# A change to a kernel

A Trainium2 kernel in Tile for eight cores. Each change is traced through the code before it is run; then its result is given, and at the end why.

## The inputs

From the reference program:

~~~python
D_MODEL = 1024
BATCH = 1
SEQ = 1024
DEPTH = 1
ATTN_HEADS = 8
HEAD_DIM = 64
KV_GROUPS = 2
HEADS_PER_GROUP = ATTN_HEADS // KV_GROUPS
ATTN_DIM = ATTN_HEADS * HEAD_DIM
KV_DIM = KV_GROUPS * HEAD_DIM
N_NSA_BRANCHES = 3
CMP_BLOCK = 32
CMP_STRIDE = 16
CMP_HIDDEN = 2 * HEAD_DIM
SLC_BLOCK = 64
N_SELECT = 16
WINDOW = 512
Q_BLOCK = 64
FORCE_BONUS = 1000.0
RWKV_HEADS = 8
RWKV_HEAD_DIM = 64
RWKV_DIM = RWKV_HEADS * RWKV_HEAD_DIM
W_LORA = 64
A_LORA = 64
G_LORA = 128
RWKV_MIX_DIM = 3 * RWKV_DIM + W_LORA + A_LORA + G_LORA
N_BRANCHES = 2
D_FF = 4 * D_MODEL
NSA_DIM = ATTN_DIM + 6 * KV_DIM + N_NSA_BRANCHES * ATTN_HEADS
PROJ_DIM = NSA_DIM + RWKV_MIX_DIM + N_BRANCHES * D_MODEL
RMS_EPS = 1e-6
GN_EPS = 64e-5
NEG_INF = -1e30
kernel_name = "nsa_rwkv7_gated_hybrid"
~~~

The reference program's inputs, by name, type and shape, before any split over the cores:

~~~text
x: bfloat16 [1, 1024, 1024]
mix_norm: bfloat16 [1, 1024]
w_in: bfloat16 [1, 1024, 5144]
q_gain: bfloat16 [1, 64]
k_gain: bfloat16 [1, 3, 64]
cmp_pos: bfloat16 [1, 2, 32, 64]
cmp_w1: bfloat16 [1, 2, 2048, 128]
cmp_w2: bfloat16 [1, 2, 128, 64]
w_attn_branch: bfloat16 [1, 512, 1024]
tok_mix: bfloat16 [1, 1792]
w0: bfloat16 [1, 512]
w_lora_up: bfloat16 [1, 64, 512]
a0: bfloat16 [1, 512]
a_lora_up: bfloat16 [1, 64, 512]
g_lora_up: bfloat16 [1, 128, 512]
k_k: bfloat16 [1, 512]
k_a: bfloat16 [1, 512]
r_k: bfloat16 [1, 8, 64]
ln_x_w: bfloat16 [1, 512]
ln_x_b: bfloat16 [1, 512]
w_rwkv_branch: bfloat16 [1, 512, 1024]
w_out: bfloat16 [1, 1024, 1024]
ffn_norm: bfloat16 [1, 1024]
w_ffn_up: bfloat16 [1, 1024, 4096]
w_ffn_down: bfloat16 [1, 4096, 1024]
~~~

## The kernel

This version passes the check below.

~~~python
import contextlib
import math
import ml_dtypes
import numpy as np
import concourse.bass as bass
from concourse import mybir
ALL = ("core_a", "core_b", "hbm")
F32 = mybir.dt.float32
BF16 = mybir.dt.bfloat16
F16 = mybir.dt.float16
ACT = mybir.ActivationFunctionType
ALU = mybir.AluOpType
AX = mybir.AxisListType
GROUP = [list(range(8))]
NEG = -1.0e30
DECAY = math.exp(-0.5)
SMALL_M = -1.0e7
def input_shard_spec():
    return {
        "x": (None, ALL, None),
        "w_lora_up": (None, None, ALL),
        "a_lora_up": (None, None, ALL),
        "g_lora_up": (None, None, ALL),
        "w0": (None, ALL),
        "a0": (None, ALL),
        "k_k": (None, ALL),
        "k_a": (None, ALL),
        "ln_x_w": (None, ALL),
        "ln_x_b": (None, ALL),
        "r_k": (None, ALL, None),
    }
def _constants():
    i = np.arange(128)
    t, s = np.meshgrid(i, i)
    row, col = s, t
    c = {}
    c["ident"] = np.eye(128)
    c["diag_qk"] = np.where(col <= row, 0.0, NEG)
    c["edge_qk"] = np.where(col > row, 0.0, NEG)
    c["diag_kq"] = np.where(row <= col, 0.0, NEG)
    c["edge_kq"] = np.where(row > col, 0.0, NEG)
    a = np.zeros((128, 2, 128))
    a[:, 0] = row < col
    a[:, 1] = row <= col
    c["amask"] = a.reshape(128, 256)
    m0 = (row // 2 == col // 2) & (row > col)
    c["level0"] = m0.T.astype(float)
    lv = np.zeros((128, 6, 64))
    for l in range(1, 7):
        b = 1 << l
        m = (row // (2 * b) == col // (2 * b)) & (row // b > col // b)
        lv[:, l - 1] = m.reshape(128, 64 // b, 2, b)[:, :, 0].reshape(128, 64)
    c["levels"] = lv.reshape(128, 384)
    blk = np.zeros((128, 128))
    blk[:64, :64] = 1
    blk[64:, 64:] = 1
    c["blockones"] = blk
    c["centre"] = np.eye(128) - blk / 64
    n = np.arange(64)
    q = np.arange(1024)
    ok = (16 * n[None, :] + 31 <= q[:, None]) & (n[None, :] < 63)
    m = np.where(ok, 0.0, NEG)
    c["cmp_qk"] = m.reshape(8, 128, 64).transpose(1, 0, 2).reshape(128, 512)
    e2 = np.zeros((128, 64))
    e2[:64] = np.eye(64)
    e2[64:] = np.eye(64)
    c["eye64"] = e2
    names = ["ident", "blockones"] + [k for k in c if k not in ("ident", "blockones")]
    off, o = {}, 0
    for k in names:
        off[k] = (o, c[k].shape[1])
        o += c[k].shape[1]
    return np.concatenate([c[k] for k in names], 1).astype(ml_dtypes.bfloat16), off
def kernel(tc, ins, outs):
    nc = tc.nc
    out = outs[0]
    PE, V, A, G, SY = nc.tensor, nc.vector, nc.scalar, nc.gpsimd, nc.sync
    def mm(o, l, r, start=True, stop=True):
        return PE.matmul(o, lhsT=l, rhs=r, start=start, stop=stop, skip_group_check=True)
    pid = nc.partition_id()
    cdata, coff = _constants()
    ctab = nc.inline_tensor(cdata, name="ctab")
    st = contextlib.ExitStack()
    with st:
        cp = st.enter_context(tc.tile_pool(name="cp", bufs=1))
        bg = st.enter_context(tc.tile_pool(name="bg", bufs=4))
        ps2 = st.enter_context(tc.tile_pool(name="ps2", bufs=2, space=bass.MemoryType.PSUM))
        ps1 = st.enter_context(tc.tile_pool(name="ps1", bufs=3, space=bass.MemoryType.PSUM))
        pso = st.enter_context(tc.tile_pool(name="pso", bufs=1, space=bass.MemoryType.PSUM))
        wks = contextlib.ExitStack()
        wk = wks.enter_context(tc.tile_pool(name="wk", bufs=1))
        def PO(shape, dt=F32):
            return pso.tile(shape, dt, tag="po", name="po")
        NOSYNC = mybir.DependencyInfo(mybir.DependencyClass.NoSync, mybir.DependencyReason.DATA)
        tabs = [[], []]
        def tab(n, inst):
            if n:
                for e in tabs[0]:
                    tc.add_manual_dep(inst.ins, e.ins.name, NOSYNC, reason="table order")
            else:
                tabs[0].append(inst)
            return inst
        def P1(shape, dt=F32):
            return ps1.tile(shape, dt, tag="p1", name="p1")
        def P2(shape, dt=F32):
            return ps2.tile(shape, dt, tag="p2", name="p2")
        def T(name, shape, dt, pool=None):
            return (pool or cp).tile(shape, dt, name=name)
        A.preload_act_table_set("abs_reciprocal_sqrt_and_small")
        w_in = ins["w_in"][0]
        ph1 = contextlib.ExitStack()
        phL = contextlib.ExitStack()
        pL = phL.enter_context(tc.tile_pool(name="phL", bufs=1, side="right"))
        p1p = ph1.enter_context(tc.tile_pool(name="ph1", bufs=1))
        xo = T("xo", [128, 1024], BF16)
        SY.dma_start(out=xo[:], in_=ins["x"][0])
        mnb = T("mnb", [128, 8], BF16)
        A.dma_start(out=mnb[:], in_=ins["mix_norm"][0].rearrange("(k p) -> p k", p=128))
        cst = T("cst", [128, cdata.shape[1]], BF16)
        A.dma_start(out=cst[:, 0:256], in_=ctab[:, 0:256])
        lw = T("lw", [128, 64], BF16)
        A.dma_start(out=lw[0:64, :], in_=ins["w_lora_up"][0])
        A.dma_start(out=lw[64:128, :], in_=ins["a_lora_up"][0])
        lg = T("lg", [128, 64], BF16)
        A.dma_start(out=lg[:], in_=ins["g_lora_up"][0])
        def C(k):
            o, n = coff[k]
            return cst[:, o:o + n]
        mkt = T("mkt", [1, 8], F32)
        marks = []
        SYNC = mybir.DependencyInfo(mybir.DependencyClass.Sync, mybir.DependencyReason.DATA)
        def mark():
            trig = [i for i in nc.cur_bb.bb.instructions if "HostgenTrigger" in type(i).__name__ or "HostgenTrigger" in str(i)][-1]
            with tc.issue_after(trig):
                m = G.memset(mkt[:, len(marks):len(marks) + 1], 0.0)
            marks.append(m)
        def hold(dma):
            tc.add_manual_dep(dma.ins, marks[-1].ins.name, SYNC, reason="after the exchange")
        wv = w_in.rearrange("(kt p) c -> p kt c", p=128)
        wL = p1p.tile([128, 8, 256], BF16, name="wL", tag="wL")
        SY.dma_start(out=wL[:], in_=wv[:, :, 2840:3096])
        wR = p1p.tile([128, 8, 256], BF16, name="wR", tag="wR")
        for j in (1, 0, 2):
            SY.dma_start(out=wR[:, :, 64 * j:64 * j + 64], in_=wv[:, :, bass.ds(pid * 64 + 1304 + 512 * j, 64)])
        SY.dma_start(out=wR[:, :, 192:256], in_=wv[:, :, bass.ds(pid * 64, 64)])
        def col(ap):
            return ap.rearrange("(p o) -> p o", o=1)
        lo64 = slice(0, 64)
        NV = 40
        vb = T("vb", [128, NV], BF16)
        vf = T("vf", [128, NV], F32)
        w2 = T("w2", [128, 2, 64], BF16)
        pos = T("pos", [32, 2, 64], BF16)
        rows = T("rows", [128, 3, 64], BF16)
        mnf = T("mnf", [128, 8], F32)
        epst = T("epst", [128, 4], F32)
        V.memset(epst[:, 0:1], 1e-6)
        V.memset(epst[:, 1:2], -0.5)
        V.memset(epst[:, 2:3], 8.0 * math.log(2.0))
        V.tensor_copy(out=mnf[:], in_=mnb[:])
        q3 = [T("q%d" % b, [128, 1024], F16) for b in range(3)]
        ksT = T("ksT", [128, 1024], F16)
        kwT = T("kwT", [128, 1024], F16)
        kcT = T("kcT", [128, 64], F16)
        mu = ins["tok_mix"][0]
        SY.dma_start(out=vb[lo64, 22:24], in_=ins["k_gain"][0, 1:3].rearrange("a c -> c a"))
        SY.dma_start(out=vb[64:128, 21:22], in_=col(ins["q_gain"][0]))
        SY.dma_start(out=vb[lo64, 16:19], in_=mu[0:1536].rearrange("(j c) -> c j", c=512)[bass.ds(pid * 64, 64), :])
        def vec(j, r=slice(0, 128)):
            return vf[r, j:j + 1]
        def rsqrt(o, i):
            G.tensor_tensor(out=o, in0=i, in1=epst[0:i.shape[0], 1:2].to_broadcast(list(i.shape)), op=ALU.pow)
        identh = T("identh", [128, 128], F16)
        V.tensor_copy(out=identh[:], in_=C("ident"))
        onesh = T("onesh", [128, 128], F16)
        ssq = T("ssq", [128, 2], F32)
        scr = p1p.tile([128, 1024], BF16, name="scr", tag="scr")
        A.activation(scr[:], xo[:], ACT.Square, accum_out=ssq[:, 0:1])
        ssq_ = tab(0, A.activation(ssq[:, 1:2], ssq[:, 0:1], ACT.Abs_reciprocal_sqrt, scale=1.0 / 1024, bias=epst[:, 0:1]))
        with tc.issue_after(ssq_.ins):
            ld = A.dma_start
            ld(out=vb[:, 19:21], in_=mu[1536:1792].rearrange("(k p) -> p k", p=128))
            for j, k in enumerate(["w0", "a0", "k_k", "k_a"]):
                ld(out=vb[lo64, 24 + j:25 + j], in_=col(ins[k][0]))
            ld(out=vb[lo64, 28:29], in_=col(ins["r_k"][0].flatten()))
        dg = T("dg", [128, 128], F16, p1p)
        V.tensor_scalar(out=dg[:], in0=C("ident"), scalar1=ssq[:, 1:2], scalar2=None, op0=ALU.mult)
        uo = [T("uo%d" % h, [128, 4, 128], F16, p1p) for h in range(2)]
        wKV = p1p.tile([128, 8, 768], BF16, name="wKV", tag="wKV")
        sqk_ = T("sqk_", [128, 256], F16, p1p)
        rsk = T("rsk", [128, 256], F32, p1p)
        gk = T("gk", [128, 2, 3, 128], F16, pL)
        lo_ = T("lo_", [128, 2, 128], F16, p1p)
        kvR = T("kvR", [128, 8, 2, 3, 128], F16, pL)
        w1 = T("w1", [128, 32, 128], BF16, pL)
        wG = T("wG", [128, 8, 260], BF16, pL)
        uT = [T("uT%d" % h, [128, 8, 4, 128], F16, pL) for h in range(2)]
        for h in range(2):
            pt = P1([128, 4, 128])
            for k in range(4):
                mm(pt[:, k, :], xo[:, (4 * h + k) * 128:(4 * h + k + 1) * 128], dg[:])
            uo_ = V.tensor_tensor(out=uo[h][:], in0=pt[:], in1=mnf[:, 4 * h:4 * h + 4].unsqueeze(2).to_broadcast([128, 4, 128]), op=ALU.mult)
            with tc.collective(replica_groups=GROUP, shared_outs=[uT[h][:]], sems=1, stream="u%d" % h) as cc:
                (rv,) = cc.sems
                cc.remote_dma_broadcast_einops(uT[h][:], uo[h][:], remote_sem=rv, repeat="R p k t -> S p R k t")
                cc.wait_inc(rv, 16, acquire=[uT[h][:]])
        with tc.issue_after(uo_.ins):
            gv = nc.vector.partition_id() // 4
            gvt = T("gvt", [1, 1], F32)
            V.tensor_copy(out=gvt[:], in_=epst[0:1, bass.ds(gv, 1)])
            V.tensor_copy(out=onesh[:], in_=C("blockones"))
            hi64 = slice(64, 128)
            for t_ in (ksT, kwT, *q3):
                V.memset(t_[hi64, :], 0.0)
            V.memset(kcT[:], 0.0)
            for t_ in (ksT, kwT, kcT):
                V.memset(t_[64:66, :], 256.0)
        lor = T("lor", [128, 2, 1026], F16, p1p)
        G.memset(lor[:, :, 0:2], 0.0)
        pl = P1([128, 2, 128])
        for j in range(2):
            for kt in range(8):
                mm(pl[:, j, :], wL[:, kt, 128 * j:128 * j + 128], uo[kt // 4][:, kt % 4, :], kt == 0, kt == 7)
        A.activation(lo_[:], pl[:], ACT.Copy)
        lview = lor[:, :, 2:1026].rearrange("p j (r t) -> p j r t", t=128)
        with tc.collective(replica_groups=GROUP, shared_outs=[lview], sems=1, stream="l") as cc:
            (rv,) = cc.sems
            cc.remote_dma_broadcast_einops(lview, lo_[:], remote_sem=rv, repeat="R p j t -> S p j R t")
            cc.wait_inc(rv, 16, acquire=[lview])
        mark()
        with tc.issue_after(uo_.ins):
            V.tensor_copy(out=vb[64:128, 16:19], in_=vb[0:64, 16:19])
            V.tensor_copy(out=vb[64:128, 24:29], in_=vb[0:64, 24:29])
            V.tensor_copy(out=vb[64:128, 22:24], in_=vb[0:64, 22:24])
            V.tensor_copy(out=vf[:, 16:21], in_=vb[:, 16:21])
            V.tensor_copy(out=vf[:, 24:29], in_=vb[:, 24:29])
            V.tensor_copy(out=vf[:, 22:24], in_=vb[:, 22:24])
            V.tensor_scalar(out=vf[:, 29:34], in0=vb[:, 16:21], scalar1=-1.0, scalar2=1.0, op0=ALU.mult, op1=ALU.add)
            V.tensor_scalar(out=vf[:, 34:36], in0=vb[:, 24:26], scalar1=0.5, scalar2=None, op0=ALU.mult)
            V.tensor_scalar(out=vf[:, 36:37], in0=vb[:, 27:28], scalar1=0.5, scalar2=None, op0=ALU.mult)
            V.tensor_scalar(out=vf[:, 37:38], in0=vb[:, 27:28], scalar1=-0.5, scalar2=1.0, op0=ALU.mult, op1=ALU.add)
            V.tensor_scalar(out=vf[64:128, 38:39], in0=vb[64:128, 21:22], scalar1=0.125, scalar2=None, op0=ALU.mult)
        hold(SY.dma_start(out=wKV[:], in_=wv[:, :, 512:1280]))
        for d, n, o in [(0, 128, pid * 128 + 3096), (128, 128, pid * 128 + 4120), (256, 3, pid * 3 + 1280)]:
            hold(SY.dma_start(out=wG[:, :, d:d + n], in_=wv[:, :, bass.ds(o, n)]))
        hold(SY.dma_start(out=vb[:, 8:16], in_=ins["ffn_norm"][0].rearrange("(k p) -> p k", p=128)))
        hold(SY.dma_start(out=cst[:, 256:], in_=ctab[:, 256:]))
        hold(SY.dma_start(out=w2[:], in_=ins["cmp_w2"][0].rearrange("c h d -> h c d")))
        hold(SY.dma_start(out=pos[:], in_=ins["cmp_pos"][0].rearrange("c j d -> j c d")))
        hold(SY.dma_start(out=rows[:, 0, :], in_=ins["k_gain"][0, 0].partition_broadcast(128)))
        hold(SY.dma_start(out=rows[:, 1, :], in_=ins["ln_x_w"][0].partition_broadcast(128)))
        hold(SY.dma_start(out=rows[:, 2, :], in_=ins["ln_x_b"][0].partition_broadcast(128)))
        for c in range(2):
            hold(SY.dma_start(out=w1[64 * c:64 * c + 64], in_=ins["cmp_w1"][0, c].rearrange("(j d) h -> d j h", d=64)))
        pw = P1([128, 512])
        for _ in range(13):
            mm(pw[:], onesh[:], uo[1][:])
        def proj(c0):
            p = P2([128, 1024])
            for kh in range(2):
                for h in range(2):
                    for kt in range(4 * kh, 4 * kh + 4):
                        mm(p[:, 512 * h:512 * h + 512], wR[:, kt, c0:c0 + 128],
                           uT[kh][:, 4 * h:4 * h + 4, kt % 4, :], kt == 0, kt == 7)
            return p
        psh = {}
        for nm in ("r", "k", "v"):
            psh[nm] = T("sh_" + nm, [128, 514], F16, p1p)
        mix = {}
        def mixup(j, nm):
            s = psh[nm]
            G.memset(s[0:64, 0:2], 0.0)
            V.tensor_copy(out=s[64:128, 1:2], in_=s[0:64, 513:514])
            m = T("m_" + nm, [128, 512], F16, wk)
            V.tensor_scalar(out=m[:], in0=s[:, 2:514], scalar1=vec(29 + j), scalar2=None, op0=ALU.mult)
            V.scalar_tensor_tensor(out=m[:], in0=s[:, 1:513], scalar=vec(16 + j), in1=m[:], op0=ALU.mult, op1=ALU.add)
            mix[nm] = m
        p0 = proj(0)
        def evac(nm, p, r):
            for h in range(2):
                A.activation(psh[nm][64 * h:64 * h + 64, 2:514], p[r, 512 * h:512 * h + 512], ACT.Copy)
        evac("k", p0, slice(64, 128))
        mixup(1, "k")
        sq = T("sqk", [128, 512], BF16, wk)
        A.activation(sq[:], mix["k"][:], ACT.Square, scale=vec(26))
        pk = P1([128, 512])
        mm(pk[:], C("blockones"), sq[:])
        rn = T("rn", [128, 512], F32, wk)
        V.tensor_scalar(out=rn[:], in0=pk[:], scalar1=1e-24, scalar2=None, op0=ALU.max)
        tab(0, A.activation(rn[:], rn[:], ACT.Abs_reciprocal_sqrt))
        lm = []
        def lomix(j):
            m = T("ml%d" % j, [128, 1024], F16, wk)
            V.tensor_scalar(out=m[:], in0=lor[:, j, 2:1026], scalar1=vec(32 + j), scalar2=None, op0=ALU.mult)
            V.scalar_tensor_tensor(out=m[:], in0=lor[:, j, 1:1025], scalar=vec(19 + j), in1=m[:], op0=ALU.mult, op1=ALU.add)
            lm.append(m)
        lomix(0)
        p = proj(128)
        w5 = wKV[:].rearrange("p k (a v g c) -> p k a v g c", a=3, v=2, g=2)
        pk4 = P1([128, 4, 128])
        for a_, o in enumerate((256, 512, 0, 128)):
            for kt in range(8):
                mm(pk4[:, a_, :], wKV[:, kt, o:o + 128], uo[kt // 4][:, kt % 4, :], kt == 0, kt == 7)
        rq = slice(64, 128)
        sq = p1p.tile([128, 1024], F16, name="sqq", tag="scr")
        A.activation(sq[rq, :], p[rq, :], ACT.Square, scale=0.125)
        rs_t = p1p.tile([128, 1024], F32, name="rs_t", tag="wL")
        for h in range(2):
            pm = P1([128, 512])
            mm(pm[rq, :], onesh[rq, rq], sq[rq, 512 * h:512 * h + 512])
            tab(0, A.activation(rs_t[rq, 512 * h:512 * h + 512], pm[rq, :], ACT.Abs_reciprocal_sqrt, bias=epst[rq, 0:1]))
        A.activation(sqk_[:], pk4[:, 0:2].rearrange("p g t -> p (g t)"), ACT.Square, scale=0.125)
        pm = P1([128, 256])
        mm(pm[:], onesh[:], sqk_[:])
        tab(0, A.activation(rsk[:], pm[:], ACT.Abs_reciprocal_sqrt, bias=epst[:, 0:1]))
        pvv = P1([128, 2, 2, 64])
        for kt in range(8):
            mm(pvv[:], uo[kt // 4][:, kt % 4, :], w5[:, kt, 1:3, 1, :, :], kt == 0, kt == 7)
        tab(1, A.activation(lm[0][0:64, :], lm[0][0:64, :], ACT.Tanh))
        za, aa = T("zw", [128, 512], F32, wk), T("za", [128, 512], F16, wk)
        for j, dst in enumerate((za, aa)):
            pz = P1([128, 512])
            r = slice(64 * j, 64 * j + 64)
            for h in range(2):
                mm(pz[64 * h:64 * h + 64, :], lw[r, :], lm[0][r, 512 * h:512 * h + 512])
            tab(1, A.activation(dst[:], pz[:], ACT.Tanh, scale=0.5, bias=vec(34 + j)))
        for a_ in range(2):
            ra = slice(64 * a_, 64 * a_ + 64)
            for g in range(2):
                rg = slice(64 * g, 64 * g + 64)
                V.scalar_tensor_tensor(out=gk[ra, g, 0, :], in0=pk4[rg, a_, :], scalar=vec(22 + a_, rg),
                                       in1=rsk[rg, 128 * a_:128 * a_ + 128], op0=ALU.mult, op1=ALU.mult)
                V.tensor_copy(out=gk[ra, g, 1, :], in_=pk4[rg, 2 + a_, :])
        for a_ in range(2):
            V.tensor_copy(out=gk[:, :, 2, 64 * a_:64 * a_ + 64], in_=pvv[:, a_])
        with tc.collective(replica_groups=GROUP, shared_outs=[kvR[:]], sems=1, stream="k") as cc:
            (rv,) = cc.sems
            cc.remote_dma_broadcast_einops(kvR[:], gk[:], remote_sem=rv, repeat="R p g a t -> S p R g a t")
            cc.wait_inc(rv, 16, acquire=[kvR[:]])
        evac("r", p0, slice(0, 64))
        mixup(0, "r")
        evac("v", p, slice(0, 64))
        mixup(2, "v")
        vt = T("vt", [128, 8, 2, 65], F16)
        kv = T("kv", [128, 1024], F16, wk)
        G.memset(vt[:, :, :, 64:65], 1.0)
        own = lambda r, a_: kvR[r, :, bass.ds(gv, 1), a_, :].squeeze(2)
        t8 = lambda ap: ap.rearrange("p (r t) -> p r t", t=128)
        rkv_sel = []
        rkv_sel.append(lambda: V.tensor_copy(out=t8(kv[:]), in_=own(slice(0, 128), 1)))
        rkv_sel.append(lambda: V.tensor_copy(out=t8(ksT[0:64, :]), in_=own(slice(0, 64), 0)))
        rkv_sel.append(lambda: V.tensor_copy(out=t8(kwT[0:64, :]), in_=own(slice(64, 128), 0)))
        rkv_sel.append(lambda: V.tensor_copy(out=vt[:, :, :, 0:64], in_=own(slice(0, 128), 2).rearrange("p r (a c) -> p r a c", a=2)))
        ldc = wk.tile([128, 4, 129], F32, name="ldc", tag="d1")
        V.memset(ldc[:, :, 0:1], 0.0)
        v3 = lambda t: t[:].rearrange("p (a b) -> p a b", a=4)
        f2 = lambda t: t[:].rearrange("p a b -> p (a b)")
        V.tensor_scalar(out=ldc[:, :, 1:129], in0=v3(za), scalar1=-0.5 * DECAY, scalar2=-0.5 * DECAY, op0=ALU.mult, op1=ALU.add)
        cm = wk.tile([128, 4, 129], F32, name="cm", tag="d0")
        V.memset(cm[:], 1.0)
        V.memset(cm[:, :, 0:1], 0.0)
        L = wk.tile([128, 4, 129], F32, name="L", tag="d2")
        anc_s = V.tensor_tensor_scan(out=f2(L), data0=f2(cm), data1=f2(ldc), initial=0.0, op0=ALU.mult, op1=ALU.add)
        lmid = T("lmid", [128, 4, 1], F32, wk)
        V.tensor_copy(out=lmid[:], in_=L[:, :, 64:65])
        V.tensor_tensor(out=L[:], in0=L[:], in1=lmid[:].to_broadcast([128, 4, 129]), op=ALU.subtract)
        Ep, En = wk.tile([128, 4, 129], F32, name="Ep", tag="d0"), wk.tile([128, 4, 129], F32, name="En", tag="d1")[:, :, 0:128]
        tab(1, A.activation(Ep[:], L[:], ACT.Exp))
        tab(1, A.activation(En, L[:, :, 1:129], ACT.Exp, scale=-1.0))
        lomix(1)
        V.scalar_tensor_tensor(out=q3[0][0:64, :], in0=p[rq, :], scalar=vec(38, rq),
                               in1=rs_t[rq, :], op0=ALU.mult, op1=ALU.mult)
        for b in (1, 2):
            G.tensor_copy(out=q3[b][0:64, :], in_=q3[0][0:64, :])
        fc = T("fc", [128, 4], F32, wk)
        lm2 = T("lm2", [128, 4], F32, wk)
        V.memset(lm2[:], 0.0)
        V.tensor_copy(out=lm2[:, 0:3], in_=lmid[:, 1:4, 0])
        V.tensor_copy(out=lm2[0:64, 3:4], in_=lmid[64:128, 0, :])
        V.tensor_tensor(out=fc[:], in0=lm2[:], in1=L[:, :, 128], op=ALU.add)
        anc_a = tab(1, A.activation(fc[:], fc[:], ACT.Exp))
        gts = T("gts", [128, 8, 3], F32)
        sgs = T("sgs", [128, 8, 2, 128], F16, pL)
        def gate(b):
            p = P2([128, 8, 128])
            for h in range(2):
                hs4 = slice(4 * h, 4 * h + 4)
                for kt in range(8):
                    mm(p[:, hs4, :], wG[:, kt, 128 * b:128 * b + 128], uT[kt // 4][:, hs4, kt % 4, :], kt == 0, kt == 7)
                tab(1, A.activation(sgs[:, hs4, b, :], p[:, hs4, :], ACT.Tanh, scale=0.5))
        gate(0)
        gate(1)
        pt = PO([128, 8, 3])
        for i in range(8):
            for kt in range(8):
                mm(pt[:, i, :], uT[kt // 4][:, i, kt % 4, :], wG[:, kt, 256:259], kt == 0, kt == 7)
        tab(1, A.activation(gts[:], pt[:], ACT.Tanh, scale=0.5))
        sg = T("sg", [128, 8, 2, 128], F16)
        with tc.collective(replica_groups=GROUP, shared_outs=[sg[:]], sems=1, stream="g") as cc:
            (rv,) = cc.sems
            cc.remote_dma_broadcast_einops(sg[:], sgs[:], remote_sem=rv, rearrange="R p S b t -> S p R b t")
            cc.wait_inc(rv, 16, acquire=[sg[:]])
        mark()
        tail = False
        def wload(src, pool=None):
            t_ = (pool or bg).tile([128, 8, 1024], BF16, tag="big", name="big")
            d_ = SY.dma_start(out=t_[:], in_=src)
            if tail or pool is None:
                hold(d_)
            if tail:
                tc.add_manual_dep(d_.ins, m_b.ins.name, SYNC, reason="after the exchange")
            return t_
        kt8 = lambda ap: ap.rearrange("(kt p) c -> p kt c", p=128)
        wab = bg.tile([128, 8, 1024], BF16, tag="big", name="big")
        hold(SY.dma_start(out=wab[:, 0:4, :], in_=kt8(ins["w_attn_branch"][0])))
        hold(SY.dma_start(out=wab[:, 4:8, :], in_=kt8(ins["w_rwkv_branch"][0])))
        wo = wload(kt8(ins["w_out"][0]))
        up_src = lambda j: kt8(ins["w_ffn_up"][0])[:, :, 1024 * j:1024 * j + 1024]
        dn_src = lambda j: kt8(ins["w_ffn_down"][0][1024 * j:1024 * j + 1024, :])
        wup = [wload(up_src(j)) for j in range(2)]
        tab(1, A.activation(lm[1][:], lm[1][:], ACT.Tanh, scale=0.5))
        V.tensor_scalar(out=lm[1][:], in0=lm[1][:], scalar1=0.5, scalar2=0.5, op0=ALU.mult, op1=ALU.add)
        gT = T("gT", [128, 8, 64], F16, wk)
        pg = P1([128, 8, 64])
        for i in range(8):
            mm(pg[:, i, :], lm[1][:, i * 128:(i + 1) * 128], lg[:])
        A.activation(gT[:], pg[:], ACT.Copy)
        ph1.close()
        ph2 = contextlib.ExitStack()
        rk = ph2.enter_context(tc.tile_pool(name="rk", bufs=1, reuse_waits="tile"))
        pha = contextlib.ExitStack()
        ident = C("ident")
        def R(name, shape, dt):
            return rk.tile(shape, dt, name=name)
        rec = [T("rec%d" % b, [128, 8, 64], BF16) for b in range(2)]
        def a2a(dst, src, stream):
            with tc.collective(replica_groups=GROUP, shared_outs=[dst[:]], sems=1, stream=stream) as cc:
                (rv,) = cc.sems
                inc = cc.remote_dma_broadcast_einops(dst[:], src[:], remote_sem=rv, rearrange="R p S f -> S p R f")
                cc.wait_inc(rv, 16, acquire=[dst[:]])
        def branch(b, pool):
            pt = pool([128, 4, 128], BF16)
            rv = rec[b][:].rearrange("p a b -> p (a b)")
            for k in range(4):
                PE.transpose(pt[:, k, :], rv[:, 128 * k:128 * k + 128], ident)
            yT = T("yT%d" % b, [128, 4, 128], BF16)
            V.tensor_copy(out=yT[:], in_=pt[:])
            for n in range(2):
                p = pool([128, 4, 128])
                for m in range(4):
                    for k in range(4):
                        mm(p[:, m, :], wab[:, 4 * b + k, 512 * n + 128 * m:512 * n + 128 * m + 128], yT[:, k, :], k == 0, k == 3)
                ms = slice(4 * n, 4 * n + 4)
                if b == 0:
                    V.scalar_tensor_tensor(out=mga[:, ms, :], in0=sg[:, ms, 0, :], scalar=1.0, in1=p[:], op0=ALU.add, op1=ALU.mult)
                else:
                    V.scalar_tensor_tensor(out=mgb[:, ms, :], in0=sg[:, ms, 1, :], scalar=1.0, in1=p[:], op0=ALU.add, op1=ALU.mult)
                    V.tensor_tensor(out=mT[:, ms, :], in0=mgb[:, ms, :], in1=mga[:, ms, :], op=ALU.add)
        kk = rn
        V.scalar_tensor_tensor(out=kk[:], in0=mix["k"][:], scalar=vec(26), in1=rn[:], op0=ALU.mult, op1=ALU.mult)
        km = R("km", [128, 512], F16)
        sa = R("sa", [128, 512], F32)
        V.tensor_scalar(out=km[:], in0=aa[:], scalar1=vec(36), scalar2=vec(37), op0=ALU.mult, op1=ALU.add)
        V.tensor_tensor(out=km[:], in0=km[:], in1=mix["k"][:], op=ALU.mult)
        AR = R("AR", [128, 4, 2, 128], BF16)
        V.scalar_tensor_tensor(out=sa[:], in0=aa[:], scalar=1.0, in1=kk[:], op0=ALU.add, op1=ALU.mult)
        V.scalar_tensor_tensor(out=AR[:, :, 0, :], in0=v3(kk), scalar=-1.0, in1=Ep[:, :, 0:128], op0=ALU.mult, op1=ALU.mult)
        Bt = R("Bt", [128, 4, 128], BF16)
        V.scalar_tensor_tensor(out=Bt[:], in0=v3(sa), scalar=0.5, in1=En, op0=ALU.mult, op1=ALU.mult)
        V.tensor_tensor(out=AR[:, :, 1, :], in0=v3(mix["r"]), in1=Ep[:, :, 1:129], op=ALU.mult)
        Kt = R("Kt", [128, 4, 128], BF16)
        anc_v = V.tensor_tensor(out=Kt[:], in0=v3(km), in1=En, op=ALU.mult)
        with tc.issue_after(anc_v.ins):
            V.tensor_copy(out=vf[:, 8:16], in_=vb[:, 8:16])
        rr = R("rr", [128, 512], F16)
        rkb = R("rkb", [128, 4, 128], BF16)
        G.tensor_scalar(out=rr[:], in0=mix["r"][:], scalar1=vec(28), scalar2=None, op0=ALU.mult)
        G.tensor_tensor(out=f2(rkb), in0=km[:], in1=rr[:], op=ALU.mult)
        kvs = [f() for f in rkv_sel]
        amask = C("amask").rearrange("p (a b) -> p a b", a=2)
        AM = R("AM", [128, 8, 4, 128], BF16)
        lev = C("levels").rearrange("p (l t) -> p l t", l=6)
        X = rk.tile([128, 8, 128], F16, name="X")
        XT = rk.tile([128, 8, 128], F16, name="XT")
        tb = lambda ap, n: ap.unsqueeze(1).to_broadcast([128, n, ap.shape[-1]])
        def y1():
            t_ = rk.tile([128, 8, 128], F16, name="Y1", tag="Y1", bufs=2)
            G.memset(t_[:], 0.0)
            return t_
        Y1s = [y1(), y1()]
        masks = []
        for g in range(2):
            gs = slice(4 * g, 4 * g + 4)
            for c in range(4 * g, 4 * g + 4):
                h, j = divmod(c, 4)
                r = slice(64 * h, 64 * h + 64)
                pa = P1([128, 4, 128])
                ar = AR[r, j, :, :].rearrange("p a b -> p (a b)")
                mm(pa[:, 0:2, :].rearrange("p a b -> p (a b)"), Bt[r, j, :], ar)
                am_pe = mm(pa[:, 2:4, :].rearrange("p a b -> p (a b)"), Kt[r, j, :], ar)
                am_ = V.tensor_tensor(out=AM[:, c, 0:2], in0=pa[:, 0:2], in1=amask[:, 0:2], op=ALU.mult)
                if True:
                    for k_ in kvs:
                        tc.add_manual_dep(am_.ins, k_.ins.name, NOSYNC, reason="keys first")
                A.activation(AM[:, c, 2:4], pa[:, 2:4], ACT.Copy)
                masks.append(c)
            V.tensor_tensor(out=XT[:, gs], in0=AM[:, gs, 0, :], in1=tb(C("level0"), 4), op=ALU.mult)
            V.tensor_tensor(out=XT[:, gs], in0=XT[:, gs], in1=tb(identh[:], 4), op=ALU.add)
            px = P1([128, 4, 128], F16)
            for c in range(4):
                PE.transpose(px[:, c, :], XT[:, 4 * g + c, :], identh[:])
            A.activation(X[:, gs], px[:], ACT.Copy)
        for c in masks:
            G.tensor_tensor(out=AM[:, c, 2:4], in0=AM[:, c, 2:4], in1=amask[:, 0:2], op=ALU.mult)
        def level(l):
            b = 1 << l
            Y1 = Y1s[l - 1] if l < 3 else y1()
            half = lambda t, c, o: t[:, c, :].rearrange("p (n e b) -> p n e b", e=2, b=b)[:, :, o, :]
            halves = lambda t, gs, o: t[:, gs, :].rearrange("p c (n e b) -> p (c n) e b", e=2, b=b)[:, :, o, :]
            pk_ = lambda p: p[:].rearrange("p c (n b) -> p (c n) b", b=b)
            pc_ = lambda p, c: p[:, c, :].rearrange("p (n b) -> p n b", b=b)
            for g in range(2):
                gs = slice(4 * g, 4 * g + 4)
                p = P1([128, 4, 64])
                for c in range(4):
                    mm(pc_(p, c), AM[:, 4 * g + c, 0, :], half(X, 4 * g + c, 0))
                v4 = lambda ap: ap.rearrange("p c (n b) -> p c n b", b=b)
                V.tensor_tensor(out=Y1[:, gs, :].rearrange("p c (n e b) -> p c n e b", e=2, b=b)[:, :, :, 0, :], in0=v4(p[:]),
                                in1=v4(tb(lev[:, l - 1, :], 4)), op=ALU.mult)
                p = P1([128, 4, 64])
                for c in range(4):
                    mm(pc_(p, c), Y1[:, 4 * g + c, :], half(XT, 4 * g + c, 1))
                if l < 6:
                    p2 = P1([128, 4, 64])
                    for c in range(4):
                        mm(pc_(p2, c), XT[:, 4 * g + c, :], half(Y1, 4 * g + c, 0), True, False)
                        mm(pc_(p2, c), identh[:], half(X, 4 * g + c, 0), False, True)
                V.tensor_tensor(out=halves(XT, gs, 1), in0=halves(XT, gs, 1), in1=pk_(p), op=ALU.add)
                if l < 6:
                    A.activation(halves(X, gs, 0), pk_(p2), ACT.Copy)
        level(1)
        vb16 = R("vb16", [128, 512], BF16)
        G.tensor_copy(out=vb16[:], in_=mix["v"][:])
        TM = {}
        for nm, src in (("K", lambda j: Kt[:, j, :]), ("B", lambda j: Bt[:, j, :]),
                        ("A", lambda j: AR[:, j, 0, :]), ("V", lambda j: vb16[:, 128 * j:128 * j + 128])):
            pt = P1([128, 4, 128], BF16)
            for j in range(4):
                PE.transpose(pt[:, j, :], src(j), ident)
            if nm == "A":
                TM["AAV"] = R("AAV", [128, 8, 2, 64], BF16)
                for h in range(2):
                    V.tensor_copy(out=TM["AAV"][:, 4 * h:4 * h + 4, 0, :], in_=pt[:, :, 64 * h:64 * h + 64])
            else:
                TM[nm] = R("tm" + nm, [128, 8, 64], BF16)
                for h in range(2):
                    A.activation(TM[nm][:, 4 * h:4 * h + 4, :], pt[:, :, 64 * h:64 * h + 64], ACT.Copy)
        AAV = TM["AAV"]
        pt = P1([128, 4, 128])
        for j in range(4):
            mm(pt[:, j, :], vb16[:, 128 * j:128 * j + 128], C("centre"))
        TM["Vc"] = R("tmVc", [128, 8, 64], BF16)
        for h in range(2):
            A.activation(TM["Vc"][:, 4 * h:4 * h + 4, :], pt[:, :, 64 * h:64 * h + 64], ACT.Copy)
        pb = P1([128, 8])
        for j in range(4):
            mm(pb[:, 2 * j:2 * j + 2], rkb[:, j, :], C("blockones")[:, 0:128:64])
        bon = R("bon", [128, 2, 4], F32)
        V.tensor_copy(out=bon[:].rearrange("p h j -> p j h"), in_=pb[:].rearrange("p (j h) -> p j h", h=2))
        level(2)
        p = P1([128, 8, 64])
        for c in range(8):
            mm(p[:, c, :], AM[:, c, 2, :], TM["Vc"][:, c, :])
        A.activation(AAV[:, :, 1, :], p[:], ACT.Copy)
        for l in range(3, 7):
            level(l)
        GH = R("GH", [128, 8, 2, 64], BF16)
        for g in range(2):
            p = P1([128, 4, 128])
            for c in range(4):
                mm(p[:, c, :], XT[:, 4 * g + c, :], AAV[:, 4 * g + c].rearrange("p a b -> p (a b)"))
            gho, ghi = GH[:, 4 * g:4 * g + 4].rearrange("p c a b -> p c (a b)"), p[:]
            if g:
                A.activation(gho, ghi, ACT.Copy)
            else:
                V.tensor_copy(out=gho, in_=ghi)
        pQ, pP, pR = P1([128, 4, 64]), P1([128, 4, 64]), P1([128, 4, 128])
        cr = lambda c: (slice(64 * (c // 4), 64 * (c // 4) + 64), c % 4)
        for c in range(8):
            r, j = cr(c)
            mm(pQ[r, j, :], TM["K"][:, c, :], TM["Vc"][:, c, :], True, False)
            mm(pQ[r, j, :], TM["B"][:, c, :], GH[:, c, 1, :], False, True)
        mm(pP[:], ident, C("eye64").unsqueeze(1).to_broadcast([128, 4, 64]), True, False)
        for c in range(8):
            r, j = cr(c)
            mm(pP[r, j, :], GH[:, c, 0, :], TM["B"][:, c, :], False, True)
        mm(pR[:], ident, AR[:, :, 1, :], True, False)
        for c in range(8):
            r, j = cr(c)
            mm(pR[r, j, :], GH[:, c, 0, :], AM[:, c, 1, :], False, True)
        fQ = R("fQ", [128, 4, 64], F32)
        V.tensor_tensor(out=fQ[:], in0=pQ[:], in1=fc[:].unsqueeze(2).to_broadcast([128, 4, 64]), op=ALU.mult)
        PT = R("PT", [128, 4, 64], BF16)
        A.activation(PT[:], pP[:], ACT.Copy)
        RG = R("RG", [128, 4, 128], BF16)
        A.activation(RG[:], pR[:], ACT.Copy)
        bc = lambda t, n=8: t.unsqueeze(2).to_broadcast([128, n, 64])
        row8 = lambda k: rows[:, k, :].unsqueeze(1).to_broadcast([128, 8, 64])
        wg = R("wg", [128, 8, 64], F16)
        G.tensor_tensor(out=wg[:], in0=gT[:], in1=row8(1), op=ALU.mult)
        bv = wk.tile([128, 8, 64], F32, name="bv", tag="d2")
        G.tensor_tensor(out=bv[:], in0=TM["V"][:], in1=bc(bon[:].rearrange("p h j -> p (h j)")), op=ALU.mult)
        G.tensor_tensor(out=bv[:], in0=bv[:], in1=row8(2), op=ALU.add)
        G.tensor_tensor(out=bv[:], in0=bv[:], in1=gT[:], op=ALU.mult)
        yc = wk.tile([128, 8, 64], F32, name="yc", tag="d0")
        ysq = wk.tile([128, 8, 64], F32, name="ysq", tag="d1")
        var = R("var", [128, 8], F32)
        ybb = R("ybb", [128, 8, 64], BF16)
        def out_half(h):
            r = slice(64 * h, 64 * h + 64)
            py = P1([128, 4, 64])
            for j in range(4):
                c = 4 * h + j
                mm(py[:, j, :], AM[:, c, 1, :], GH[:, c, 1, :], True, False)
                mm(py[:, j, :], AM[:, c, 3, :], TM["Vc"][:, c, :], False, c == 0)
                if c:
                    mm(py[:, j, :], RG[r, j, :], Z[r, j, :], False, True)
            g = slice(4 * h, 4 * h + 4)
            A.activation(ysq[:, g], py[:], ACT.Square)
            V.tensor_tensor(out=yc[:, g], in0=py[:], in1=wg[:, g], op=ALU.mult)
            V.tensor_reduce(out=var[:, g], in_=ysq[:, g], axis=AX.X, op=ALU.add)
            V.tensor_scalar(out=var[:, g], in0=var[:, g], scalar1=1.0 / 64, scalar2=64e-5, op0=ALU.mult, op1=ALU.add)
            rsqrt(var[:, g], var[:, g])
            V.tensor_tensor(out=yc[:, g], in0=yc[:, g], in1=bc(var[:, g], 4), op=ALU.mult)
            V.tensor_tensor(out=ybb[:, g], in0=yc[:, g], in1=bv[:, g], op=ALU.add)
        Z = R("Z", [128, 4, 64], BF16)
        G.memset(Z[0:64, 0, :], 0.0)
        for c in range(7):
            r, j = cr(c)
            r2, j2 = cr(c + 1)
            if c == 0:
                V.tensor_copy(out=Z[r2, j2, :], in_=fQ[r, j, :])
                continue
            pz = P1([128, 64])
            mm(pz[r, :], PT[r, j, :], Z[r, j, :])
            V.scalar_tensor_tensor(out=Z[r2, j2, :], in0=pz[r, :], scalar=fc[r, j:j + 1], in1=fQ[r, j, :],
                                   op0=ALU.mult, op1=ALU.add)
            if c == 4:
                out_half(0)
        out_half(1)
        a2a(rec[1], ybb, "b")
        mark()
        m_b = marks[-1]
        kcmp = T("kcmp", [64, 64], F16)
        vc1 = T("vc1", [64, 65], F16)
        V.memset(vc1[:], 0.0)
        V.memset(vc1[:, 64:65], 1.0)
        V.memset(kcmp[:], 0.0)
        hid = T("hid", [128, 2, 63], F16)
        hb = T("hb", [128, 2], F32)
        posT = T("posT", [128, 32], BF16)
        pp = PO([128, 32], BF16)
        PE.transpose(pp[:], pos[:].rearrange("j c d -> j (c d)"), C("ident")[0:32, 0:32])
        V.tensor_copy(out=posT[:], in_=pp[:])
        kvw = kv[:].rearrange("p (n s) -> p s n", s=16)
        ph = PO([128, 2, 64])
        for c in range(2):
            r = slice(64 * c, 64 * c + 64)
            pc_ = ph[:, c, :]
            for j in range(32):
                mm(pc_[:, 0:63], w1[r, j, :], kvw[r, j % 16, j // 16:j // 16 + 63], j == 0, j == 31)
            for j in range(32):
                mm(pc_[:, 63:64], w1[r, j, :], posT[r, j:j + 1], j == 0, j == 31)
            V.tensor_copy(out=hb[:, c:c + 1], in_=pc_[:, 63:64])
            h0 = T("h0%d" % c, [128, 63], F32, wk)
            h1 = T("h1%d" % c, [128, 63], F32, wk)
            V.tensor_scalar(out=h0[:], in0=pc_[:, 0:63], scalar1=hb[:, c:c + 1], scalar2=None, op0=ALU.add)
            V.scalar_tensor_tensor(out=h1[:], in0=h0[:], scalar=0.044715, in1=h0[:], op0=ALU.mult, op1=ALU.mult)
            V.scalar_tensor_tensor(out=h1[:], in0=h1[:], scalar=1.0, in1=h0[:], op0=ALU.add, op1=ALU.mult)
            tab(1, A.activation(h1[:], h1[:], ACT.Tanh, scale=math.sqrt(2.0 / math.pi)))
            V.scalar_tensor_tensor(out=hid[:, c, :], in0=h1[:], scalar=1.0, in1=h0[:], op0=ALU.add, op1=ALU.mult)
        phL.close()
        bg2 = st.enter_context(tc.tile_pool(name="bg2", bufs=1, side="right", reuse_waits="tile"))
        at = pha.enter_context(tc.tile_pool(name="at", bufs=1, side="right", reuse_waits="tile"))
        wup.append(wload(up_src(2), bg2))
        mx = T("mx", [128, 3, 8], F32)
        m2 = T("m2", [128, 3, 8, 2], F16, at)
        q0 = q3[0]
        def finish_max(b):
            V.tensor_scalar(out=mx[:, b, :], in0=mx[:, b, :], scalar1=SMALL_M, scalar2=-1.0 / 256, op0=ALU.max, op1=ALU.mult)
            V.tensor_copy(out=m2[:, b, :, 0], in_=mx[:, b, :])
            V.tensor_tensor(out=m2[:, b, :, 1], in0=mx[:, b, :], in1=m2[:, b, :, 0], op=ALU.subtract)
            p = P2([128, 1024])
            for i in range(8):
                mm(p[64:66, i * 128:(i + 1) * 128], m2[:, b, i, :], identh[:])
            A.activation(q3[b][64:66, :], p[64:66, :], ACT.Copy)
        def max_slc(i):
            qi = q0[:, i * 128:(i + 1) * 128]
            w = (i + 1) * 128
            p = P2([128, 1024])
            for n in range(0, w, 512):
                e = min(n + 512, w)
                mm(p[:, n:e], qi, ksT[:, n:e])
            mm(p[:, i * 128:w], ident, C("diag_qk"), False, True)
            V.tensor_reduce(out=mx[:, 1, i:i + 1], in_=p[:, 0:w], axis=AX.X, op=ALU.max)
        def max_win(i):
            qi = q0[:, i * 128:(i + 1) * 128]
            lo = max(0, i - 4)
            n0 = (i + 1 - lo)
            p = P2([128, 1024])
            for a0 in range(0, n0, 4):
                a1 = min(a0 + 4, n0)
                mm(p[:, a0 * 128:a1 * 128], qi, kwT[:, (lo + a0) * 128:(lo + a1) * 128])
            mm(p[:, (n0 - 1) * 128:n0 * 128], ident, C("diag_qk"), False, True)
            if i >= 4:
                mm(p[:, 0:128], ident, C("edge_qk"), False, True)
            V.tensor_reduce(out=mx[:, 2, i:i + 1], in_=p[:, 0:n0 * 128], axis=AX.X, op=ALU.max)
        def max_cmp():
            p = PO([128, 8, 64])
            mm(p[:].rearrange("p a b -> p (a b)"), ident, C("cmp_qk"), True, False)
            for i in range(8):
                mm(p[:, i, :], q0[:, i * 128:(i + 1) * 128], kcT[:], False, i == 7)
            V.tensor_reduce(out=mx[:, 0, :], in_=p[:], axis=AX.X, op=ALU.max)
        V.tensor_scalar(out=gts[:], in0=gts[:], scalar1=0.5, scalar2=0.5, op0=ALU.mult, op1=ALU.add)
        ya = T("ya", [128, 8, 64], F32, at)
        yab = T("yab", [128, 8, 64], BF16)
        scl = T("scl", [128, 8], F32)
        pts = {}
        def expo(b, j):
            p = P2([128, 1024])
            if b == 0:
                for n in range(2):
                    mm(p[0:64, 512 * n:512 * n + 512], kcT[:], q3[0][:, 512 * n:512 * n + 512])
                for i in range(8):
                    mm(p[0:64, 128 * i:128 * i + 128], C("cmp_qk")[:, 64 * i:64 * i + 64], ident, False, True)
                pt = at.tile([128, 1024], F16, name="ptc")
                A.activation(pt[0:63, :], p[0:63, :], ACT.Exp)
            else:
                kT = ksT if b == 1 else kwT
                hi = 8 if b == 1 else min(8, j + 5)
                w = (hi - j) * 128
                for n in range(0, w, 512):
                    e = min(n + 512, w)
                    mm(p[:, n:e], kT[:, j * 128:(j + 1) * 128], q3[b][:, j * 128 + n:j * 128 + e])
                mm(p[:, 0:128], ident, C("diag_kq"), False, True)
                if b == 2 and hi == j + 5:
                    mm(p[:, 512:640], ident, C("edge_kq"), False, True)
                pt = at.tile([128, (8 - j) * 128], F16, name="pt%d" % j, tag="pt%d" % j)
                A.activation(pt[:, 0:w], p[:, 0:w], ACT.Exp)
            pts[b, j] = pt
        def weigh(b, g):
            po = PO([128, 4, 65])
            for i4 in range(4):
                i = 4 * g + i4
                if b == 0:
                    mm(po[:, i4, :], pts[0, 0][0:63, i * 128:(i + 1) * 128], vc1[0:63, :])
                else:
                    lo = 0 if b == 1 else max(0, i - 4)
                    for j in range(lo, i + 1):
                        mm(po[:, i4, :], pts[b, j][:, (i - j) * 128:(i - j + 1) * 128], vt[:, j, b - 1, :],
                           j == lo, j == i)
            gs = slice(4 * g, 4 * g + 4)
            sc = at.tile([128, 4, 1], F32, name="sc", tag="sc", bufs=4)
            V.tensor_scalar(out=sc[:], in0=po[:, :, 64:65], scalar1=1e-30, scalar2=None, op0=ALU.max)
            V.reciprocal(out=sc[:], in_=sc[:])
            V.tensor_tensor(out=sc[:], in0=sc[:], in1=gts[:, gs, b:b + 1], op=ALU.mult)
            scb = sc[:].to_broadcast([128, 4, 64])
            if b == 1:
                V.tensor_tensor(out=ya[:, gs, :], in0=po[:, :, 0:64], in1=scb, op=ALU.mult)
            else:
                tmp = at.tile([128, 4, 64], F32, name="tmp", tag="tmp", bufs=2)
                V.tensor_tensor(out=tmp[:], in0=po[:, :, 0:64], in1=scb, op=ALU.mult)
                dst = yab if b == 0 else ya
                G.tensor_tensor(out=dst[:, gs, :], in0=ya[:, gs, :], in1=tmp[:], op=ALU.add)
        for i in range(8):
            max_slc(i)
        finish_max(1)
        pc = PO([64, 2, 64])
        for c in range(2):
            mm(pc[0:63, c, :], hid[:, c, :], w2[:, c, :])
        kf = T("kf", [64, 64], F32)
        sk = T("sk", [64, 2], F32)
        V.tensor_scalar(out=kf[0:63, :], in0=pc[0:63, 0, :], scalar1=0.5, scalar2=None, op0=ALU.mult)
        V.tensor_scalar(out=vc1[0:63, 0:64], in0=pc[0:63, 1, :], scalar1=0.5, scalar2=None, op0=ALU.mult)
        junk = T("junk", [64, 64], F32)
        A.activation(junk[0:63, :], kf[0:63, :], ACT.Square, accum_out=sk[0:63, 0:1])
        V.tensor_scalar(out=sk[0:63, 0:1], in0=sk[0:63, 0:1], scalar1=1.0 / 64, scalar2=1e-6, op0=ALU.mult, op1=ALU.add)
        rsqrt(sk[0:63, 1:2], sk[0:63, 0:1])
        V.scalar_tensor_tensor(out=kcmp[0:63, :], in0=kf[0:63, :], scalar=sk[0:63, 1:2],
                               in1=rows[0:63, 0, :], op0=ALU.mult, op1=ALU.mult)
        pk = PO([64, 64], F16)
        PE.transpose(pk[:], kcmp[:], identh[0:64, 0:64])
        V.tensor_copy(out=kcT[0:64, :], in_=pk[:])
        for i in range(8):
            max_win(i)
            expo(1, i)
            if i == 3:
                weigh(1, 0)
        finish_max(2)
        weigh(1, 1)
        max_cmp()
        finish_max(0)
        for j in range(8):
            expo(2, j)
            if j == 3:
                weigh(2, 0)
        expo(0, 0)
        weigh(2, 1)
        for g in range(2):
            weigh(0, g)
        a2a(rec[0], yab, "a")
        mark()
        mga = T("mga", [128, 8, 128], F32)
        branch(0, PO)
        pha.close()
        ph2.close()
        wks.close()
        dn = st.enter_context(tc.tile_pool(name="dn", bufs=2, reuse_waits="tile"))
        tl = st.enter_context(tc.tile_pool(name="tl", bufs=1, reuse_waits="tile"))
        tail = True
        wup.append(wload(up_src(3), dn))
        wdn = [wload(dn_src(0), dn)]
        wdn += [wload(dn_src(j)) for j in range(1, 4)]
        def TL(name, shape, dt):
            return tl.tile(shape, dt, name=name)
        mgb = TL("mgb", [128, 8, 128], F32)
        mT = TL("mT", [128, 8, 128], BF16)
        branch(1, P1)
        x1 = TL("x1", [128, 1024], F32)
        x1b = TL("x1b", [128, 1024], BF16)
        hT = TL("hT", [128, 8, 128], BF16)
        p = P2([128, 1024])
        hs = TL("hs", [128, 4], F32)
        junk2 = TL("junk2", [128, 512], BF16)
        for kh in range(2):
            for n in range(2):
                for k in range(4 * kh, 4 * kh + 4):
                    mm(p[:, 512 * n:512 * n + 512], mT[:, k, :], wo[:, k, 512 * n:512 * n + 512], k == 0, k == 7)
        for n in range(2):
            ns = slice(512 * n, 512 * n + 512)
            V.scalar_tensor_tensor(out=x1b[:, ns], in0=p[:, ns], scalar=0.5, in1=xo[:, ns], op0=ALU.mult, op1=ALU.add)
            pt = P1([128, 4, 128], BF16)
            for k in range(4):
                PE.transpose(pt[:, k, :], x1b[:, 512 * n + 128 * k:512 * n + 128 * k + 128], ident)
            V.tensor_tensor(out=hT[:, 4 * n:4 * n + 4], in0=pt[:],
                            in1=vf[:, 8 + 4 * n:12 + 4 * n].unsqueeze(2).to_broadcast([128, 4, 128]), op=ALU.mult)
        for n in range(2):
            ns = slice(512 * n, 512 * n + 512)
            V.scalar_tensor_tensor(out=x1[:, ns], in0=p[:, ns], scalar=0.5, in1=xo[:, ns], op0=ALU.mult, op1=ALU.add)
            A.activation(junk2[:], x1[:, ns], ACT.Square, accum_out=hs[:, n:n + 1])
        V.tensor_tensor(out=hs[:, 2:3], in0=hs[:, 0:1], in1=hs[:, 1:2], op=ALU.add)
        V.tensor_scalar(out=hs[:, 2:3], in0=hs[:, 2:3], scalar1=1.0 / 1024, scalar2=1e-6, op0=ALU.mult, op1=ALU.add)
        V.reciprocal(out=hs[:, 3:4], in_=hs[:, 2:3])
        act = TL("act", [128, 32, 128], BF16)
        for f4 in range(8):
            p = P1([128, 4, 128])
            for f in range(4):
                ff = 4 * f4 + f
                w = wup[ff // 8]
                o = (ff % 8) * 128
                for k in range(8):
                    mm(p[:, f, :], w[:, k, o:o + 128], hT[:, k, :], k == 0, k == 7)
            rl = tl.tile([128, 4, 128], F32, name="rl", tag="rl", bufs=2)
            A.activation(rl[:], p[:], ACT.Relu)
            V.tensor_tensor(out=act[:, 4 * f4:4 * f4 + 4], in0=rl[:], in1=rl[:], op=ALU.mult)
        c0 = 0
        for n, nw in enumerate((320, 320, 256, 128)):
            ns = slice(c0, c0 + nw)
            c0 += nw
            ev = TL("ev%d" % n, [128, 8, nw], BF16)
            fo = TL("fo%d" % n, [128, nw], BF16)
            p = P1([128, nw])
            for k in range(32):
                mm(p[:], act[:, k, :], wdn[k // 8][:, k % 8, ns], k == 0, k == 31)
            V.scalar_tensor_tensor(out=fo[:], in0=p[:], scalar=hs[:, 3:4], in1=x1[:, ns], op0=ALU.mult, op1=ALU.add)
            with tc.collective(replica_groups=GROUP, shared_outs=[ev[:]], sems=1, stream="f%d" % n) as cc:
                (rv,) = cc.sems
                cc.remote_dma_broadcast_einops(ev[:], fo[:], remote_sem=rv, repeat="R p f -> S p R f")
                cc.wait_inc(rv, 16, acquire=[ev[:]])
            SY.dma_start(out=out[0].rearrange("(r p) c -> p r c", p=128)[:, :, ns], in_=ev[:])
~~~

## The check

Each version is built for the chip and then run in the instruction-level simulator with its race detector on. The run must end, and the outputs must be finite and agree with the reference within bounds. A version can fail by a data race, a semaphore race, a deadlock, NaN or inf, wrong values, a read of memory that it has not written, or a refusal by the build. The simulator fills memory that was never written with NaN and refuses most reads of bytes that still belong to an earlier tile. Tile gives a tile its slot at its first write; tiles of one tag take their slots in the order in which the code first writes them, while other ready work may be reordered; a deadlock over slots is found when the kernel is built.

## Change 1, to the kernel above

~~~diff
--- before.py
+++ after.py
@@ -770,8 +770,8 @@
             else:
                 tmp = at.tile([128, 4, 64], F32, name="tmp", tag="tmp", bufs=2)
                 V.tensor_tensor(out=tmp[:], in0=po[:, :, 0:64], in1=scb, op=ALU.mult)
-                dst = yab if b == 0 else ya
-                G.tensor_tensor(out=dst[:, gs, :], in0=ya[:, gs, :], in1=tmp[:], op=ALU.add)
+                dst, eng = (ya, G) if b == 0 else (yab, V)
+                eng.tensor_tensor(out=dst[:, gs, :], in0=ya[:, gs, :], in1=tmp[:], op=ALU.add)
         for i in range(8):
             max_slc(i)
         finish_max(1)
@@ -791,23 +791,23 @@
         pk = PO([64, 64], F16)
         PE.transpose(pk[:], kcmp[:], identh[0:64, 0:64])
         V.tensor_copy(out=kcT[0:64, :], in_=pk[:])
+        max_cmp()
         for i in range(8):
             max_win(i)
             expo(1, i)
             if i == 3:
                 weigh(1, 0)
         finish_max(2)
+        finish_max(0)
+        expo(0, 0)
         weigh(1, 1)
-        max_cmp()
-        finish_max(0)
         for j in range(8):
             expo(2, j)
+            if j < 2:
+                weigh(0, j)
             if j == 3:
                 weigh(2, 0)
-        expo(0, 0)
         weigh(2, 1)
-        for g in range(2):
-            weigh(0, g)
         a2a(rec[0], yab, "a")
         mark()
         mga = T("mga", [128, 8, 128], F32)
~~~

### Trace

1. Hunks in order.
 - `weigh`, branches b=0 and b=2: the destination and engine swap. b=0 now does `ya += tmp` on G; b=2 does `yab = ya + tmp` on V. Buffers: `ya`, `yab`, `tmp` (tag `tmp`, bufs=2).
 - `max_cmp()` moves ahead of the `max_win` loop. It touches one `po` tile, `mx[:, 0, :]`, `kcT` and `q0`.
 - `finish_max(0)` and `expo(0, 0)` move to between `finish_max(2)` and `weigh(1, 1)`. They touch `m2[:, 0]`, two `p2` tiles, `q3[0][64:66]` and `ptc`.
 - `weigh(0, 0)` and `weigh(0, 1)` move to j=0 and j=1 of the `expo(2, j)` loop. They touch `po`, `sc` and `tmp`.

2. Does the running sum still have its terms in order? For g=0 the calls are `weigh(1,0)` at i=3 (writes `ya[:,0:4]`), `weigh(0,0)` at j=0 (G adds in place), then `weigh(2,0)` at j=3 (V writes `yab[:,0:4]`). For g=1 they are `weigh(1,1)` before the loop, `weigh(0,1)` at j=1 and `weigh(2,1)` after the loop. Each half of `yab` therefore gets all three branches, and b=2 comes last both times. Only the fp32 summation order differs.

3. Is the V instruction legal? Its inputs are `ya` and `tmp`, both F32 in SBUF and both starting at partition 0, so the quadrant hazard that the Trainium skill gives for two SBUF inputs on VectorE does not apply. Output `yab` is bf16 in SBUF, where the 4-byte PSUM write rule has no bearing. G's operands are all in SBUF too; `po` is read only by V. The G write of `ya` followed by the V read crosses engines, and Tile sees both through the tile and inserts the wait.

4. `max_cmp()` early: is `kcT` ready? Rows 0:64 come from `V.tensor_copy(out=kcT[0:64, :], in_=pk[:])`, the line just above. Rows 64:66 are 256.0 and the rest zero, from the memsets. `cmp_qk` is loaded with `cst[:, 256:]`. `mx[:, 0, :]` has no other writer before `finish_max(0)`.

5. The sharper question is rows 64:66 of `q0`. The product with `kcT`, `ksT` or `kwT` multiplies them by 256, so a maximum taken after `finish_max(0)` would be shifted. `finish_max(0)` is the only writer of `q3[0][64:66]` after the zero memset. In the new order `max_slc` 0..7, `max_cmp` and `max_win` 0..7 all precede it, the last `max_win(7)` being in the loop above. All maxima therefore see zeros. The ACT write must follow the PE reads of `q0`, a write-after-read on one tile that Tile orders.

6. After it, who reads `q3[0]`? Only `expo(0,0)`, which needs the shift; `expo(2,j)` reads `q3[2]`, filled in rows 64:66 by `finish_max(2)`, and rows 0:64 were copied earlier. `expo(0,0)` now follows `finish_max(0)` directly, so read-after-write is in code order.

7. PSUM bank of `max_cmp`: [128,8,64] fp32 is 2 KiB, one bank. The first matmul covers the whole bank with start True; the eight later ones use False on 64 columns each, so they accumulate. In `weigh(0,g)` each group of 65 columns starts and ends in one matmul; clearing bits of neighbours leaves their data, as the Trainium skill's PSUM page states.

8. Slot order on `po` (bufs=1): `pc`, `pk`, `max_cmp`, `weigh(1,0)`, `weigh(1,1)`, `weigh(0,0)`, `weigh(0,1)`, `weigh(2,0)`, `weigh(2,1)`. Could one wait on something later? `max_cmp` is freed by its own `tensor_reduce`. `weigh(0,0)` needs `ptc`, `vc1` and `gts`, all written earlier in the code; its release needs only V reads. No tile depends on a successor.

9. Tags `pt0`..`pt7` (bufs=1) are shared by b=1 and b=2. `expo(2,0)` needs `pts[1,0]` released, whose last reader is `weigh(1,1)`, still before the loop. `weigh(2,0)` reads `pts[2,0..3]`, made by j=3; `weigh(2,1)` at i=7 reads j=3..7, all made. `ptc` has its own tag, written once, rows 0:63, and read on 0:63.

10. `p2` (bufs=2): `finish_max(2)`, `finish_max(0)`, `expo(0,0)`, then `expo(2,j)`. Each is drained by one ACT instruction; `expo(2,0)`'s ACT waits for `weigh(1,1)`, which needs `po` and existing `pt` tiles, no `p2`. There is no cycle.

11. `tmp` rotates (0,0), (0,1), (2,0), (2,1): the third waits for G's add of the first, which needs only `ya`. `sc` has four slots for six calls, each freed by V. Sizes and tags are unchanged.

12. `a2a(rec[0], yab, "a")` now sends bytes written by V rather than G. The source is a tracked tile; `a2a(rec[1], ybb, "b")` sends a V-written one by the same helper. No semaphore is added or moved, and `mark()` still follows the same trigger.

13. No fault was found. The riskiest access is the earlier write of `q3[0][64:66]`, closed by the `max_win` loop ending before `finish_max(0)`. The forecast is a pass.

Verdict before the run: it passes the check (chance of passing: 95 in 100).

### Result

The version passed the check.

## Why change 1 passed

A near version produced NaN or inf:

~~~text
concourse.bass_interp.WorkerFailure: Worker process crashed during simulation: 1 (exit code 1), 2 (exit code 1), 3 (exit code 1), 4 (exit code 1), 5 (exit code 1), 6 (exit code 1), 7 (exit code 1), 8 (exit code 1)
Worker 1 raised bass_rust.NonfiniteError: dt.float32@p2_1566_set:[[1024, 128], [1, 640]]_acted has 2482 nonfinite elements, 3.02978515625%
(The other workers' errors are in this exception's `raised`, and on stderr.)
~~~

From that version to this one:

~~~diff
--- before.py
+++ after.py
@@ -796,9 +796,8 @@
             max_win(i)
             expo(1, i)
-            if i == 2:
-                finish_max(0)
             if i == 3:
                 weigh(1, 0)
         finish_max(2)
+        finish_max(0)
         expo(0, 0)
         weigh(1, 1)
~~~

The move could break most easily at rows 64:66 of `q3[0]`. `q0 = q3[0]`, and `max_win` multiplies all 128 rows of `q0` by `kwT`, whose rows 64:66 hold 256.0. `finish_max(0)` writes minus the compressed maximum, over 256, into those rows of `q0`, as two parts that sum to it. The rule comes from the code: every maximum must be taken while the rows are still zero. In the passing version `finish_max(0)` stands after the loop that ends with `max_win(7)`, and after `max_slc` and `max_cmp()`, so Tile orders that ACT write after their PE reads.

The near version ran `finish_max(0)` at `if i == 2:`, so `max_win(3)` to `max_win(7)` read shifted scores. Their maxima in `mx[:, 2, i]` came out lower by the compressed maximum, and `finish_max(2)` subtracted too little (or too much where that maximum is negative). `expo(2, j)` then exponentiates scores raised by it, into an F16 tile. The message names an acted `p2` tile 640 wide. That fits `expo(2, j)` with j from 0 to 3. `expo(1, 3)` is also 640 wide, but it reads `ksT` and `q3[1]`, which the move does not touch, and the passing version computes it from the same operands without a nonfinite value. The message does not name the instruction, and the score sizes are not printed.

The trace in hindsight. Step 5 decided it: it asked whether a maximum is taken after `finish_max(0)`, and closed on the loop ending with `max_win(7)`. Recounted: `max_slc` 0 to 7, `max_cmp` and `max_win` 0 to 7 all precede the write. Steps 8 to 11 also recount correctly: nine `po` tiles, `expo(2,0)` after `weigh(1,1)`, four `tmp` uses over two slots, six `sc` uses over four. None rested on a left-out line. The pass settles the slot-order doubts of steps 8 to 11, since a deadlock over slots is found at the build, and in the simulator the source handover from G to V in step 12; a chip was not run.

To carry over. When a write to spare rows of a shared matmul operand is moved earlier, list every matmul that still reads the full operand after it, each loop trip included, and check that it expects the new rows.
